# Hybrid transformer block: delta-rule scan, latent attention, seven-product MLP, gated embedding

A Trainium2 kernel in Tile, and a series of changes to it. Each change is traced through the code, then its result is given.

The kernel runs one block over 1024 tokens as named steps listed in `STEPS`, followed by a static loop of MLP up-products, a static loop of 56 MLP down-products and a gate over eight token blocks. The large SBUF tiles come from the pool `slots`, whose tags `u`, `m`, `g`, `w` and `r` have 16, 8, 14, 7 and 3 slots, and `HOMES` assigns names to tags; PSUM tiles share eight banks by the tags in `BANKS`. The operands of the large float32 products are split into a high and a low F32R part, and `three` accumulates the products high·high, high·low and low·high. Each down-product's operands are prepared two entries ahead by `down_operands`, and finished PSUM sums are added into or subtracted from the rows `h[b]`. The waits for data between the DMA queues and the five engines are derived from the tiles that each instruction reads and writes.

## The inputs

The reference program's inputs, by name, type and shape:

~~~text
x: float32 [1, 1024, 1024]
p: float32 [1, 1, 1024, 256]
positions: int32 [1, 1024]
mix_norm_w: float32 [1, 1024]
w_in: float32 [1, 1024, 2480]
conv_w: float32 [1, 4, 1536]
A_log: float32 [1, 8]
dt_bias: float32 [1, 8]
gdn_norm_w: float32 [1, 64]
q_norm_w: float32 [1, 256]
w_q_b: float32 [1, 256, 768]
kv_norm_w: float32 [1, 128]
w_kv_b: float32 [1, 128, 1024]
mla_out_norm_w: float32 [1, 512]
w_out: float32 [1, 1024, 1024]
mlp_norm_w: float32 [1, 1024]
w_up: float32 [1, 1024, 4096]
w_down: float32 [1, 4096, 1024]
w_ple_proj: float32 [1, 256, 1024]
ple_post_norm_w: float32 [1, 1024]
ple_gate_norm_w: float32 [1, 1024]
w_ple_gate: float32 [1, 1024, 1024]
final_norm_w: float32 [1024]
~~~

## The kernel

This version passes the check below. Parts that the changes do not touch are left out, as marked.

~~~python
import math
from contextlib import ExitStack, nullcontext
import numpy as np
import concourse.bass as bass
import concourse.tile as tile
from concourse import mybir
from concourse._compat import with_exitstack
from concourse.masks import make_identity
F32 = mybir.dt.float32
F32R = mybir.dt.float32r
BF16 = mybir.dt.bfloat16
I32 = mybir.dt.int32
AF = mybir.ActivationFunctionType
ALU = mybir.AluOpType
AX = mybir.AxisListType
PSUM = bass.MemoryType.PSUM
DRAM = bass.MemoryType.DRAM
P = 128
T = 1024
NB = T // P
D = 1024
KT = D // P
FF = 4096
H = 8
C = 64
EPS = 1e-6
NEG = -1.0e30
ROPE = 32
SLOTS = {'u': 16, 'm': 8, 'g': 14, 'w': 7, 'r': 3}
BANKS = {'a': 4, 'p': 2, 'c': 1, 'o': 1}
HOMES = {'cst': 'r', 'gtmp': 'm', 'R': 'w', 'E': 'g', 'raw': 'r', 'sq': 'r', 'M': 'm', 'T': 'g', 'tw': 'g', 'W': 'm',
        'Uv': 'g', 'S': 'g', 'zq': 'g', 'ot': 'r', 'A': 'g', 'lat': 'u', 'kp': 'r', 'wpr': 'w', 'wph': 'w', 'qpe':
        'm', 'qpr': 'u', 'rw': 'w', 'qk0': 'm', 'qk1': 'm', 'qk2': 'm', 'qk3': 'm', 'pn': 'g', 'phl': 'w', 'oT': 'w',
        'rb': 'r', 'ple': 'g', 'plr': 'g', 'et': 'g', 'yr': 'g', 'xm': 'g', 'qT': 'g', 'kT': 'm', 'vT': 'g', 'rv':
        'm', 'kb': 'g', 'kd': 'g', 'R2': 'g', 'zq1': 'w', 'pth': 'r', 'V': 'u', 'pn0a': 'g', 'pn0b': 'g', 'mixrow':
        'm', 'yr2': 'w', 'xm7': 'm', 'wv1': 'w', 'wv0r': 'm', 'yr6': 'w', 'pn11': 'u', 'pn93': 'w', 'dump': 'g', 'R3':
        'm', 'c00': 'r', 'xm4': 'g', 'T3': 'g', 'xm6': 'r', 'x1': 'r', 'pn71': 'g', 'raw12': 'w', 'pn92': 'm', 'xm5':
        'g', 'pn6a': 'm', 'raw10': 'm', 'wn2': 'w', 'pn91': 'g', 'pn53': 'm', 'pn113': 'r', 'yr1': 'r', 'xm2': 'u',
        'pn8a': 'r', 'W2': 'g', 'raw7': 'm', 'kl2': 'w', 'h0': 'r', 'raw13': 'm', 'pn133': 'u', 'wp1r': 'r', 'qh6':
        'm', 'x3': 'u', 'x2': 'w',
        'fk': 'g', 'us': 'w', 'ts': 'w', 'dR': 'r', 'wu00': 'g', 'wu01': 'g', 'wuX': 'w', 'T52': 'm', 'T34':
        'm', 'T1u': 'm', 'T67': 'm', 'upC': 'r', 'D52': 'g', 'D1': 'g', 'D67': 'g', 'dA': 'w', 'dB': 'm',
        'b11': 'u', 'b22': 'u', 'b21g': 'g', 'b21m': 'm', 'b12g': 'g', 'b12m': 'm', 'uc2_0': 'u', 'uc2_1':
        'u', 'uc2_2': 'u', 'uc2_3': 'u', 'uc4_0': 'u', 'uc4_1': 'u', 'uc4_2': 'u', 'uc4_3': 'u', 'uc3_0': 'u',
        'uc3_1': 'u', 'uc3_2': 'u', 'uc3_3': 'u', 'uc5_0': 'u', 'uc5_1': 'u', 'uc5_2': 'u', 'uc5_3': 'u',
        'uc1_0': 'g', 'uc1_1': 'g', 'uc1_2': 'g', 'uc1_3': 'g', 'uc6_0': 'g', 'uc6_1': 'g', 'uc6_2': 'g',
        'uc6_3': 'g', 'uc7_0': 'g', 'uc7_1': 'g', 'uc7_2': 'g', 'uc7_3': 'g'}
TAGS = {'pc': 'pp', 'acc_m': 'a', 'pt_x': 'aco', 'pg': 'pp', 'pe': 'aco', 'acc_p': 'aac', 'pt_t': 'po', 'pcu': 'co',
        'pk': 'co', 'pw': 'c', 'px': 'o', 'pwt': 'co', 'put': 'co', 'pgr': 'ppco', 'pds': 'po', 'pq': 'cp', 'pav':
        'co', 'pt_y': 'c', 'pt_c': 'pp', 'pt_kp': 'aap', 'pv': 'ao', 'pv_q': 'p', 'pv_n': 'aap', 'pt_qp': 'p', 'ps_s':
        'aac', 'po_a': 'o', 'pt_p': 'p', 'pt_r': 'c', 'pss': 'co', 'pt_e': 'c', 'pe2': 'co', 'po': 'aac', 'po_o':
        'ac', 'pt_m': 'a', 'acc_u': 'p', 'po_d': 'a', 'pt_g': 'co', 'pgt': 'a', 'pm': 'a', 'um2': 'p', 'um4': 'co', 'um5':
        'a', 'um3': 'a', 'um1': 'a', 'um6': 'p', 'um7': 'co', 'dme': 'a', 'dmo': 'ppco'}
ENGS = {'sum': 'v', 'w9': 'v', 'w11': 'v', 'w12': 'v', 'w13': 'v', 'w15': 'v', 'ul': 'p', 'us': 'p', 'rope': 'v', 'yl': 'p', 'os3': 'p', 'os5': 'p', 'w7': 'p', 'dR2': 'v', 'os1': 'v', 'dR1': 'v',
        'wo': 'p', 'w4': 'p', 'w0': 'p', 'yl6_0': 'v', 'fb2': 'v', 'oe4': 'v', 'w10': 'v', 'oe7': 'p', 'wn': 'v',
        'yl4_1': 'p', 'w14': 'v', 'wv1': 'p', 'oe3': 'v', 'yl6_1': 'p', 'yl3_1': 'v', 'wn2': 'v', 'yl3_0': 'v',
        'yl5_1': 'v', 'wo6': 'p', 'oe5': 'p', 'wn1': 'p', 'yl2_0': 'p', 'ms': 'v', 'dR3': 'v', 'wo5': 'v', 'w6': 'v',
        'wo4': 'v', 'yl2_1': 'p', 'wn3': 'v', 'Sd': 'p', 'fb3': 'p', 'yl1_1': 'v', 'yl7_1': 'v', 'w1': 'v', 'dE': 'v',
        'wn0': 'p', 'ms1': 'p', 'zm': 'v', 'w8': 'v', 'zm12': 'p', 'yl5_0': 'v', 'Sd8': 'v', 'Sd9': 'v', 'Sd12': 'v'}
NGRP = 2
STEPS = """
ldx0 ldm0 start ldx2 ldx1 ldx7 ldx3 ldm1 mixcol ldm2 nx0 nx1 ldm3 ldx5 tx0_3 nx2
nx3 tx0_7 ldx4 tx0_0 tx0_1 tx1_6 tx0_5 tx0_4 columns tx1_7 tx1_1 spm0 spm2 nx5 tx0_2 masks
spm3 tx1_0 spm1 tx0_6 tx1_4 nx7 ldx6 tx1_3 tx1_2 tx1_5 misc2 nx4 nx6 tx2_5 misc0 misc1
tx2_0 la00 tx2_2 tx2_1 wl7 tx2_3 misc3 tx2_7 tx2_4 tx2_6 misc6 wl4 misc4 misc5 misc7 gates
la10 ip4 cv4 wl5 ip5 dec0 ssk0_1 dec1 cv5 wl0 wl6 ip7 ssk1_0 wl1 ssk1_1 ip6
cv7 dec3 rotary wl2 ssk3_0 dec2 cv6 ssk0_0 ssk2_1 wl10 ssk2_0 gk1 ssk3_1 cvals ip1 ip0
cv0 la01 gk0 ip2 cv1 cunit uu1 ssq0_0 ssq0_1 gk2 gk3 uu3 wl3 uu0 la11 uu2
sub sub0 ssq1_1 sub1 sub2 sub3 sub4 sub5 sub6 sub7 sub8 wl8 ssq1_0 cv2 sub9 ssq2_1
xout ssq2_0 ip3 cv3 wl13 wl9 ip8 cv8 qout0 rv0_0 rv0_1 kbd2_0 kbd1_0 ga3 qout1 ga2
ssq3_0 tl0 wl11 ip9 cv9 kbd3_0 ip11 ga1 kbd2_1 ga0 tm0 tn0 ip10 wl12 ip12 kbd1_1
rv1_0 tl1 cv10 qout3 kbd0_0 tl2 tl3 tm1 mw0 tn1 mw1 kbd3_1 tm2 tn2 rv1_1 cv11
ip13 ssq3_1 kbd0_1 cv13 tm3 tn3 mw2 rv3_1 mw3 rv3_0 rv2_0 mu0 sc0 qout2 rv2_1 mu3
sc1 mu2 mu1 sc2 wl15 sc3 wl14 ip15 cv12 ip14 cv14 lt0_2 sc4 lt1_0 lt1_1 lt0_0
lt0_1 sc5 cv15 sc6 sc7 wpe wv0 sc8 sc9 sc10 vb1 vb2 vb0 lt1_2 qp1 rq8
sc11 qp0 vb3 sc12 sc13 rkey qp7 vb6 sc14 qp2 wn0 qr00 kn0_1 ol0 vb4 vb5
kn0_0 ol2 ol3 sc15 kp0 qn0_0 ol1 oa0 qp4 qp5 kp3 oa1 ob0 qp6 qp3 qn0_1
qr01 ol6 ro0_0 s0_1 oa2 qr11 qr10 s0_3 vb7 ro0_1 s0_0 s0_2 v0_0 v0_1 v0_2 s1_0
s1_3 s1_1 v0_3 s1_2 ve0 v1_0 v1_1 v1_2 v1_3 kp1 s2_0 v1_4 ob1 v1_5 kp2 v1_6
v1_7 ob2 s2_2 oa3 s2_1 ve1 ol4 oa4 ob3 s2_3 ob4 s3_1 ol5 s3_0 oa6 v2_0
s3_3 v2_1 v2_2 oa5 ob6 s3_2 v2_3 wn1 qn1_0 ro1_0 qn1_1 kn1_1 ve2 v3_0 v3_1 kn1_0
# ... lines 82 to 98 left out
NQK = 96
def f(ap):
    return ap.bitcast(F32)
# ... lines 102 to 113 left out
def hybrid_block(ctx: ExitStack, tc: tile.TileContext, x, p, positions, mix_norm_w, w_in, conv_w,
                 A_log, dt_bias, gdn_norm_w, q_norm_w, w_q_b, kv_norm_w, w_kv_b, mla_out_norm_w,
                 w_out, mlp_norm_w, w_up, w_down, w_ple_proj, ple_post_norm_w, ple_gate_norm_w,
                 w_ple_gate, final_norm_w, out):
    nc = tc.nc
    x, out, p = x[0], out[0], p[0, 0]
    w_in, conv_w, w_q_b, w_kv_b, w_out = w_in[0], conv_w[0], w_q_b[0], w_kv_b[0], w_out[0]
    w_up, w_down, w_ple_proj, w_ple_gate = w_up[0], w_down[0], w_ple_proj[0], w_ple_gate[0]
    const = ctx.enter_context(tc.tile_pool(name="const", bufs=1))
    slots = ctx.enter_context(tc.tile_pool(name="slots", bufs=1))
    sm = ctx.enter_context(tc.tile_pool(name="sm", bufs=2))
    dr = ctx.enter_context(tc.tile_pool(name="dr", bufs=1, space=DRAM))
    psm = ctx.enter_context(tc.tile_pool(name="psm", bufs=8, space=PSUM))
    def slot(tag, name, dt=F32):
        tag = HOMES.get(name, HOMES.get(tag, tag))
        return slots.tile([P, 1024], dt, tag=tag, name=name, bufs=SLOTS[tag])
    def eng(name):
        return nc.gpsimd if ENGS.get(name, ENGS.get(name.rstrip("0123456789_"), "p")) == "p" else nc.vector
    def pp_(name, i=0):
        tag = TAGS[name][i % len(TAGS[name])]
        return psm.tile([P, 512], F32, tag=tag, name=name, bufs=BANKS[tag])
    def ctile(name, shape, dt=F32):
        return const.tile(shape, dt, name=name)
# ... lines 137 to 141 left out
    c_d = dr.tile([T, 416], F32, name="c_d")
    z_d = dr.tile([P, 4, T], F32, name="z_d")
    q_d = dr.tile([P, 4, T], F32, name="q_d")
    a_d = dr.tile([4, P, 1024], F32, name="a_d")
    u_d = dr.tile([4, P, 1024], F32, name="u_d")
    x_d = dr.tile([P, 3, 32, 32], F32, name="x_d")
    y_d = dr.tile([P, 8, T], F32, name="y_d")
    r_d = dr.tile([4, 16, P], F32, name="r_d")
    ep_d = dr.tile([T, D], F32, name="ep_d")
    h_d = dr.tile([NB, P, D], F32, name="h_d")
    i_d = [dr.tile([7, P, 2, 512], F32, name=f"i_d{q}") for q in range(FF // 512)]
    def norm_rows(src, ss_col, rstd_col, n, row, dst, dump=None):
        nc.scalar.activation(out=dst if dump is None else dump, in_=src, func=AF.Square, accum_out=ss_col)
        rsqrt_(rstd_col, ss_col, 1.0 / n)
        nc.vector.scalar_tensor_tensor(out=dst, in0=src, scalar=rstd_col, in1=row,
                                       op0=ALU.mult, op1=ALU.mult)
    def unit_rows(src, ss_col, rstd_col, n, dst, dump=None):
        nc.scalar.activation(out=dst if dump is None else dump, in_=src, func=AF.Square, accum_out=ss_col)
        rsqrt_(rstd_col, ss_col, 1.0 / n)
        nc.vector.tensor_scalar(out=dst, in0=src, scalar1=rstd_col, scalar2=None, op0=ALU.mult)
    def evac_split(src, hi, lo, scale=None):
        if scale is None:
            nc.scalar.copy(out=hi, in_=src)
            nc.vector.tensor_tensor(out=lo, in0=src, in1=f(hi), op=ALU.subtract)
        else:
            nc.scalar.activation(out=hi, in_=src, func=AF.Copy, scale=scale)
            nc.vector.scalar_tensor_tensor(out=lo, in0=src, scalar=scale, in1=f(hi), op0=ALU.mult, op1=ALU.subtract)
    def transpose_split(pt, srcs, hi, lo, scale=None):
        for i, s in enumerate(srcs):
            nc.tensor.transpose(pt[:, i * P:(i + 1) * P], s, ident)
        evac_split(pt[:, :len(srcs) * P], hi, lo, scale)
    def split_w(raw, hi, lo, name):
        nc.scalar.copy(out=hi, in_=raw)
        eng(name).tensor_tensor(out=lo, in0=raw, in1=f(hi), op=ALU.subtract)
    def load_rows(w, r0, name, tags="www"):
        raw = slot(tags[0], name + "r")
        nc.sync.dma_start(out=raw, in_=w[r0:r0 + P])
        hi, lo = slot(tags[1], name + "h", F32R), slot(tags[2], name + "l", F32R)
        split_w(raw, hi, lo, name)
        return hi, lo
    def load_cols(w, c0, name, tags="www"):
        raw = slot(tags[0], name + "r")
        nc.sync.dma_start(out=raw.rearrange("q (k c) -> q k c", k=KT),
                          in_=w[:, c0:c0 + P].rearrange("(k q) c -> q k c", q=P))
        hi, lo = slot(tags[1], name + "h", F32R), slot(tags[2], name + "l", F32R)
        split_w(raw, hi, lo, name)
        return hi, lo
    def three(outp, ah, al, bh, bl, first, last):
        nc.tensor.matmul(outp, ah, bh, start=first, stop=False)
        nc.tensor.matmul(outp, ah, bl, start=False, stop=False)
        nc.tensor.matmul(outp, al, bh, start=False, stop=last)
    def hl(t):
        return t[:, 0:512], t[:, 512:1024]
    def at_block(tiles, k, b):
        t = tiles[k, b // 4]
        o_ = (b % 4) * P
        return t[:, o_:o_ + P], t[:, 512 + o_:512 + o_ + P]
    def channel_out(acc, hi, lo, act, by_half=False):
        for gs in (((0,), (1,)) if by_half else ((0, 1),)):
            for k in range(KT):
                ks = slice(k * P, (k + 1) * P)
                for g in gs:
# ... lines 204 to 206 left out
                for g in gs:
                    nc.tensor.matmul(acc[g], lo[:, ks], act[k, g][:, 0:512], start=False, stop=(k == KT - 1))
    steps, done = {}, set()
    def step(name, *needs):
        def add(fn):
            steps[name] = (needs, fn)
            return fn
        return add
# ... lines 215 to 222 left out
    cnrow, colT = ctile("cnrow", [P, 384]), ctile("colT", [P, P])
    mixc = ctile("mixc", [P, KT])
    identb, cmask = ctile("identb", [P, P], BF16), ctile("cmask", [P, P], BF16)
    cos_t, sin_t = ctile("cos_t", [P, NB, 16]), ctile("sin_t", [P, NB, 16])
# ... lines 227 to 230 left out
    kp_d = dr.tile([2 * ROPE, T], F32R, name="kp_d")
    cU = ctile("cU", [P, 2, 1, 32])
    @step("start")
    def _():
        nc.gpsimd.memset(half_neg, -0.5)
        make_identity(nc, ident)
    @step("mixcol", "start")
    def _():
        mr = tile_("mixrow", "g")[0:KT, 0:P]
        nc.scalar.dma_start(out=mr, in_=mix_norm_w[0].rearrange("(k p) -> k p", p=P))
        pm = pp_("pm")
        nc.tensor.transpose(pm[:, 0:KT], mr, ident[0:KT, 0:KT])
        nc.scalar.copy(out=mixc, in_=pm[:, 0:KT])
    @step("masks", "start")
    def _():
        nc.gpsimd.memset(triU, 1.0)
        nc.gpsimd.affine_select(out=triU, in_=triU, compare_op=ALU.is_ge, fill=0.0, base=0,
                                pattern=[[1, P]], channel_multiplier=-1)
        nc.gpsimd.memset(triU[0:C, C:P], 0.0)
        nc.gpsimd.memset(striL, 1.0)
        nc.gpsimd.affine_select(out=striL, in_=striL, compare_op=ALU.is_gt, fill=0.0, base=0,
                                pattern=[[-1, P]], channel_multiplier=1)
        nc.gpsimd.memset(striL[C:P, 0:C], 0.0)
        nc.gpsimd.tensor_copy(out=m2[0:C], in_=triU[0:C, 0:C])
        nc.gpsimd.tensor_copy(out=m2[C:P], in_=triU[C:P, C:P])
        nc.gpsimd.memset(ones, 1.0)
        nc.gpsimd.memset(half_pos, 0.5)
        for pr in range(4):
            nc.gpsimd.memset(sums[pr], 0.0)
        nc.gpsimd.tensor_copy(out=identb, in_=ident)
        nc.gpsimd.memset(cmask, 0.0)
        nc.gpsimd.affine_select(out=cmask, in_=cmask, compare_op=ALU.is_ge, fill=NEG, base=0,
                                pattern=[[-1, P]], channel_multiplier=1)
# ... lines 264 to 268 left out
    def _():
        cols, par1, posi, alrow, dtrow = setup_parts()[:5]
        for i in range(2):
            nc.gpsimd.memset(par1[i], 0.0)
            nc.gpsimd.memset(par1[i][i * C:(i + 1) * C], 1.0)
        nc.gpsimd.memset(cols, 0.0)
        nc.sync.dma_start(out=cols[0:48], in_=conv_w.rearrange("k (m p) -> (k m) p", p=P))
        nc.sync.dma_start(out=cols[48:52], in_=mla_out_norm_w[0].rearrange("(k p) -> k p", p=P))
        for i in range(2):
            nc.sync.dma_start(out=cols[52:53, i * C:(i + 1) * C], in_=gdn_norm_w)
        nc.sync.dma_start(out=cols[64:64 + KT], in_=mlp_norm_w[0].rearrange("(k p) -> k p", p=P))
        nc.sync.dma_start(out=posi.bitcast(I32), in_=positions[0].rearrange("(b p) -> b p", p=P))
        nc.vector.tensor_copy(out=cols[96:96 + NB], in_=posi.bitcast(I32))
        nc.gpsimd.dma_start(out=alrow, in_=A_log[0].partition_broadcast(P))
        nc.gpsimd.dma_start(out=dtrow, in_=dt_bias[0].partition_broadcast(P))
        nc.gpsimd.dma_start(out=cnrow[:, 0:256], in_=q_norm_w[0].partition_broadcast(P))
        nc.gpsimd.dma_start(out=cnrow[:, 256:384], in_=kv_norm_w[0].partition_broadcast(P))
        pc = pp_("pc")
        nc.tensor.transpose(pc[:, :P], cols, ident)
        nc.scalar.copy(out=colT, in_=pc[:, :P])
    def cw(m, k):
        return colT[:, k * 12 + m:k * 12 + m + 1]
# ... lines 291 to 313 left out
    def tok_group(b):
        return next(i for i, (b0, b1) in enumerate(groups) if b0 <= b < b1)
    for b in range(NB):
        @step(f"ldx{b}")
        def _(b=b):
            nc.sync.dma_start(out=tile_(f"x{b}", "g"), in_=x[b * P:(b + 1) * P])
        @step(f"nx{b}", "start", f"ldx{b}")
        def _(b=b):
            xt = tl[f"x{b}"]
            unit_rows(xt, ssx[:, b:b + 1], rsx[:, b:b + 1], D, xt, tile_("dump", "g"))
        @step(f"misc{b}", "columns", *(f"tx{tok_group(b)}_{k}" for k in range(KT)), *(f"spm{kk}" for kk in range(4)))
        def _(b=b):
            misc(b)
    for kk in range(4):
        @step(f"ldm{kk}")
        def _(kk=kk):
            nc.sync.dma_start(out=tile_(f"mwr{kk}", "g")[:, :864].rearrange("q (k c) -> q k c", k=2),
                              in_=w_in[kk * 256:(kk + 1) * 256, 2048:2480].rearrange("(k q) c -> q k c", q=P))
        @step(f"spm{kk}", f"ldm{kk}")
        def _(kk=kk):
            misc_split(kk)
# ... lines 335 to 337 left out
            def _(b0=b0, b1=b1, k=k):
                g = b0 // 4
                uT[k, g] = tile_(f"uT{k}_{g}", "u", F32R)
                ts = slice((b0 % 4) * P, (b0 % 4) * P + (b1 - b0) * P)
                transpose_split(pp_("pt_x", k), [tl[f"x{b}"][:, k * P:(k + 1) * P] for b in range(b0, b1)],
                                *(t[:, ts] for t in hl(uT[k, g])), mixc[:, k:k + 1])
    def gt(name):
        return ctile(name, [P, 4, 2, 2, 4])
    def fl(t):
        return t.rearrange("q a e b r -> q (a e b r)")
    def at(t, b):
        return t[:, b // 2, :, b % 2, :].rearrange("q e r -> q r e")
# ... lines 350 to 360 left out
        def gtt(i):
            return gtmp[:, i * 64:(i + 1) * 64]
# ... lines 363 to 401 left out
    def decay(bp):
        R = slot("R", f"R{bp}")
        Rv = R.rearrange("q (u i) -> q u i", i=C)
        gsl = g_f[:, bp * 16:(bp + 1) * 16]
        eng(f"dR{bp}").tensor_tensor(out=Rv, in0=m2.unsqueeze(1).to_broadcast([P, 16, C]),
                                in1=gsl.unsqueeze(2).to_broadcast([P, 16, C]), op=ALU.mult)
        e = tile_(f"E{bp}", "E")
# ... lines 409 to 412 left out
        ev = e.rearrange("q (u i) -> q u i", i=C)
        eng(f"dE{bp}").tensor_tensor(out=ev, in0=ev, in1=m2.unsqueeze(1).to_broadcast([P, 16, C]), op=ALU.mult)
    @step("rotary", "columns")
    def _():
# ... lines 417 to 422 left out
        MAGIC = 1.5 * 2.0 ** 23
        for mult in (4096.0, 1.0):
            nc.vector.tensor_scalar(out=r_n, in0=r_a, scalar1=1.0 / (2.0 * math.pi * mult), scalar2=None, op0=ALU.mult)
            nc.vector.tensor_scalar(out=r_n, in0=r_n, scalar1=MAGIC, scalar2=None, op0=ALU.add)
            nc.vector.tensor_scalar(out=r_n, in0=r_n, scalar1=MAGIC, scalar2=None, op0=ALU.subtract)
            for part in two_pi_parts(mult, 11, 4):
                nc.vector.scalar_tensor_tensor(out=r_a, in0=r_n, scalar=-part, in1=r_a, op0=ALU.mult, op1=ALU.add)
        LIM = 3.1415925
# ... lines 431 to 439 left out
    for m in range(16):
        @step(f"wl{m}")
        def _(m=m):
            wq_[m] = load_cols(w_in, m * P if m < 12 else 1536 + (m - 12) * P, f"w{m}")
        @step(f"ip{m}", f"wl{m}", "columns", *(f"tx{g}_{k}" for g in range(len(groups)) for k in range(KT)))
        def _(m=m):
            hi, lo = wq_[m]
            acc = [pp_("acc_p") for _ in range(2)]
            channel_out(acc, hi, lo, uT)
            raw = slot("raw", f"raw{m}")
            for g in range(2):
                hs = slice(g * 512, (g + 1) * 512)
                if m >= 12:
                    nc.scalar.activation(out=raw[:, hs], in_=acc[g], func=AF.Silu)
                else:
                    nc.scalar.copy(out=raw[:, hs], in_=acc[g])
            tl[f"raw{m}"] = raw
        @step(f"cv{m}", f"ip{m}")
        def _(m=m):
            raw = tl[f"raw{m}"]
            if m >= 12:
                eng(f"zm{m}").tensor_scalar(out=raw, in0=raw, scalar1=colT[:, 52:53], scalar2=None, op0=ALU.mult)
                nc.sync.dma_start(out=z_d[:, m - 12], in_=raw)
                return
            cv = tile_(pname[m], pname[m][:2])
            nc.vector.tensor_scalar(out=cv, in0=raw, scalar1=cw(m, 3), scalar2=None, op0=ALU.mult)
            for s in (1, 2, 3):
                nc.vector.scalar_tensor_tensor(out=cv[:, s:], in0=raw[:, :1024 - s], scalar=cw(m, 3 - s),
                                               in1=cv[:, s:], op0=ALU.mult, op1=ALU.add)
            nc.scalar.activation(out=cv, in_=cv, func=AF.Silu)
# ... lines 470 to 487 left out
            def _(pr=pr, g=g):
                sumsq(kT[pr], pr, ss_k, g)
            @step(f"ssq{pr}_{g}", f"cv{pr}", "start")
            def _(pr=pr, g=g):
                sumsq(qT[pr], pr, ss_q, g)
    @step("cvals", "gates", *(f"ssk{pr}_{g}" for pr in range(4) for g in range(2)))
    def _():
        nc.vector.tensor_scalar(out=c_t, in0=ss_k, scalar1=EPS, scalar2=None, op0=ALU.add)
        nc.vector.reciprocal(out=c_t, in_=c_t)
        nc.vector.tensor_tensor(out=c_t, in0=c_t, in1=beta, op=ALU.mult)
        rsqrt_(fl(cnk), fl(ss_k), 1.0, power=0.5)
        nc.vector.tensor_tensor(out=cnk, in0=c_t, in1=cnk, op=ALU.mult)
        nc.vector.tensor_tensor(out=ceG, in0=c_t, in1=eG, op=ALU.mult)
        nc.vector.tensor_scalar(out=negc, in0=c_t, scalar1=-1.0, scalar2=None, op0=ALU.mult)
    @step("cunit", "cvals")
    def _():
        cUf = cU.rearrange("u d a i -> u (d a i)")
        pcu = pp_("pcu")
        nc.tensor.transpose(pcu[0:64, 0:P], fl(c_t), ident)
        for i in range(2):
            nc.vector.tensor_copy(out=cUf[i * 64:(i + 1) * 64], in_=pcu[0:64, i * C:(i + 1) * C])
    @step("rq8", "masks", *(f"ssq{pr}_{g}" for pr in range(4) for g in range(2)))
    def _():
        rsqrt_(fl(rq8), fl(ss_q), 1.0)
        nc.vector.tensor_scalar(out=rq8, in0=rq8, scalar1=0.125, scalar2=None, op0=ALU.mult)
# ... lines 513 to 527 left out
        return t, t.rearrange("u (j i) -> u j i", i=32)
    udv = u_d.rearrange("b (e j) (u i) -> b e j u i", e=2, i=C)
    for bp in range(4):
        @step(f"dec{bp}", "gates")
        def _(bp=bp):
            decay(bp)
        @step(f"gk{bp}", f"dec{bp}", *(f"cv{4 + pr}" for pr in range(4)))
        def _(bp=bp):
            u = slot("M", f"M{bp}")
            gram(bp, kT, u, tl[f"E{bp}"])
            nc.sync.dma_start(out=u_d[bp], in_=u)
        @step(f"uu{bp}", f"gk{bp}")
        def _(bp=bp):
            for par in range(2):
                u0 = par * 64 + bp * 16
                for d in range(2):
                    js = slice(d * 32, (d + 1) * 32)
                    nc.sync.dma_start(out=ux(f"UU{d}")[1][u0:u0 + 16],
                                      in_=udv[bp, par, js, :, js].rearrange("j u i -> u j i"))
        @step(f"ga{bp}", f"gk{bp}", *(f"cv{pr}" for pr in range(4)))
        def _(bp=bp):
            gram(bp, qT, tl[f"E{bp}"], tl[f"E{bp}"])
            nc.sync.dma_start(out=a_d[bp], in_=tl[f"E{bp}"])
    for pr in range(4):
        @step(f"qout{pr}", f"cv{pr}")
        def _(pr=pr):
            nc.sync.dma_start(out=q_d[:, pr], in_=tl[qT[pr]])
    @step("sub", "cunit", *(f"uu{bp}" for bp in range(4)))
    def _():
        for d in range(2):
            (U_, Uv_), (X_, _x) = ux(f"UU{d}"), ux(f"X{d}")
            nc.vector.tensor_tensor(out=Uv_, in0=Uv_, in1=cU[:, d].to_broadcast([P, 32, 32]), op=ALU.mult)
            nc.scalar.mul(out=X_, in_=U_, mul=-1.0)
            nc.gpsimd.memset(X_[:, 0:1024:33], 1.0)
        tile_("sub_t", "g")
    def substitute(j):
        w = 31 - j
        for d in range(2):
            Uv_, Xv_ = ux(f"UU{d}")[1], ux(f"X{d}")[1]
            tv = tl["sub_t"][:, d * 256:d * 256 + j * w].rearrange("u (r i) -> u r i", r=j)
            nc.vector.tensor_tensor(out=tv, in0=Xv_[:, 0:j, j:j + 1].to_broadcast([P, j, w]),
                                 in1=Uv_[:, j:j + 1, j + 1:32].to_broadcast([P, j, w]), op=ALU.mult)
            nc.vector.tensor_tensor(out=Xv_[:, 0:j, j + 1:32], in0=Xv_[:, 0:j, j + 1:32], in1=tv, op=ALU.subtract)
    for i in range(10):
        @step(f"sub{i}", "sub" if i == 0 else f"sub{i - 1}")
        def _(i=i):
            for j in range(1 + 3 * i, 4 + 3 * i):
                substitute(j)
    @step("xout", "sub9")
    def _():
        for d in range(2):
            nc.sync.dma_start(out=x_d[:, d], in_=tl[f"X{d}"])
        nc.vector.tensor_copy(out=ux("UU0")[1], in_=ux("X0")[1].rearrange("u r i -> u i r"))
        nc.sync.dma_start(out=x_d[:, 2], in_=tl["UU0"])
    def scaled_tokens(pt, g, pr, dst, sc):
# ... lines 583 to 592 left out
            def _(pr=pr, g=g):
                scaled_tokens(four_blocks(tl[vT[pr]], g), g, pr, "rv", cnk)
            @step(f"kbd{pr}_{g}", "cvals", f"cv{4 + pr}")
            def _(pr=pr, g=g):
                pt = four_blocks(tl[kT[pr]], g)
                scaled_tokens(pt, g, pr, "kb", ceG)
                scaled_tokens(pt, g, pr, "kd", eD)
# ... lines 600 to 630 left out
    def t_merge2(bp):
# ... lines 632 to 639 left out
        for par in range(2):
            rs = slice(par * C, par * C + 32)
            nc.scalar.copy(out=uv[rs, :, 32:64], in_=pxv[rs])
    def make_w(bp):
        tv = tl[f"T{bp}"].rearrange("q (e b r i) -> q e b r i", e=2, b=2, r=4)
# ... lines 645 to 658 left out
    def make_u(bp):
# ... lines 660 to 662 left out
        for e in range(2):
            put = pp_("put", e)
            pv_ = put.rearrange("q (b r d) -> q b r d", b=2, r=4)
            for bb in range(2):
                for pr in range(4):
                    for par in range(2):
                        rows = slice(par * C, (par + 1) * C)
                        nc.tensor.matmul(pv_[rows, bb, pr], tv[rows, e, bb, pr], rvv[rows, bb, pr, e],
                                         start=True, stop=True)
            nc.scalar.copy(out=u_[:, e * 512:(e + 1) * 512], in_=put)
        Uv[bp] = u_.rearrange("q (e b r d) -> q e b r d", e=2, b=2, r=4)
    for bp in range(4):
# ... lines 675 to 680 left out
    def scan_chunk(t):
# ... lines 682 to 684 left out
        S = states[t]
        rows = slice(par * C, (par + 1) * C)
        more = t + 1 < 2 * NB
        if more:
            Sn = tile_(f"S{t // 4}", "S")[:, (t % 4) * 256:(t % 4 + 1) * 256].rearrange("q (r d) -> q r d", r=4)
            states.append(Sn)
            Sd = sm.tile([P, 4, C], F32, tag="Sd", name="Sd")
        pairs = [range(i, i + 4 // NGRP) for i in range(0, 4, 4 // NGRP)]
        if t > 0:
            for i, prs in enumerate(pairs):
                rs = slice(prs[0], prs[-1] + 1)
                if more:
                    eng(f"Sd{t}").tensor_tensor(out=Sd[:, rs], in0=S[:, rs],
                                                in1=sdS[:, par, bp, bb, rs].unsqueeze(2).to_broadcast([P, len(prs), C]),
                                                op=ALU.mult)
                pgr = [pp_("pgr", 2 * i + e).rearrange("q (x r d) -> q x r d", x=2, r=4)[:, 0] for e in range(2)]
# ... lines 701 to 731 left out
    def out_a(b):
# ... lines 733 to 761 left out
        so = sm.tile([P, 4, H], F32, tag="so", name="so", bufs=3)
# ... lines 763 to 783 left out
    cT = {}
    def rope(dst, src, b0, nb, nh, w, en=nc.vector):
        wv = w[:, :nb * nh * 16].rearrange("q (b h d) -> q b h d", b=nb, h=nh)
        sh = [P, nb, nh, 16]
# ... lines 788 to 812 left out
    def _():
        krs, rw = setup_parts()[6:8]
        kr = krs.rearrange("q (b h d) -> q b h d", b=NB, h=1)
        rope(kr, kpe.unsqueeze(2), 0, NB, 1, rw)
        kp = tile_("kp", "kp", F32R)
        for g in range(2):
            pt = pp_("pt_kp")
            for i in range(4):
                nc.tensor.transpose(pt[0:ROPE, i * P:(i + 1) * P], kr[:, 4 * g + i, 0], ident)
            gs = slice(g * 512, (g + 1) * 512)
            nc.scalar.copy(out=kp[0:ROPE, gs], in_=pt[0:ROPE])
            nc.vector.tensor_tensor(out=kp[ROPE:2 * ROPE, gs], in0=pt[0:ROPE], in1=f(kp[0:ROPE, gs]), op=ALU.subtract)
        nc.gpsimd.dma_start(out=kp_d, in_=kp[0:2 * ROPE])
# ... lines 826 to 863 left out
    def value_w(v):
        wt_["v", v] = load_part([wkv3[:, 4 * v:4 * v + 4, C:2 * C]], f"wv{v}")
    @step("wpe")
    def _():
        wt_["pe"] = load_part([w_[:, :, C:NQK] for w_ in wq3], "wpe")
# ... lines 869 to 877 left out
    SC = float(np.float32(NQK) ** np.float32(-0.5))
    def evac_q(src, hi, lo):
        nc.scalar.activation(out=hi, in_=src, func=AF.Copy, scale=SC)
        nc.vector.scalar_tensor_tensor(out=lo, in0=src, scalar=SC, in1=f(hi), op0=ALU.mult, op1=ALU.subtract)
    def qk_tile(n, part, hh):
        return tile_(f"{n}{part}{hh}", f"qk{hh // 2}", F32R)
# ... lines 884 to 911 left out
    def scores_block(u, i):
# ... lines 913 to 919 left out
        st = sm.tile([P, 4], F32, tag="stat", name="stat", bufs=8)
# ... lines 921 to 963 left out
    def finish_a(pr):
# ... lines 965 to 970 left out
        rs_ = sm.tile([16, P], F32, tag="rs_", name="rs_", bufs=1)
# ... lines 972 to 1011 left out
    def _():
        ple["row"] = slot("ple", "rowp")
        nc.gpsimd.dma_start(out=ple["row"], in_=ple_post_norm_w[0].partition_broadcast(P))
        ple["w"] = [load_rows(w_ple_proj, k * P, f"wp{k}", ("plr", "ple", "ple")) for k in range(2)]
# ... lines 1016 to 1020 left out
    def ple_out(b):
# ... lines 1022 to 1025 left out
        ss = sm.tile([P, 4], F32, tag="se", name="se", bufs=2)
# ... lines 1027 to 1082 left out
    uc, fk = {}, {}
    def split_sum(t, s_, name="sum"):
        nc.scalar.copy(out=t[:, 0:512], in_=s_)
        eng(name).tensor_tensor(out=t[:, 512:1024], in0=s_, in1=f(t[:, 0:512]), op=ALU.subtract)
    def uc_split(i, k, s_, name="sum"):
        uc[i, k] = slot("uc", f"uc{i}_{k}", F32R)
        split_sum(uc[i, k], s_, name)
# ... lines 1090 to 1094 left out
    def first_half(k):
# ... lines 1096 to 1101 left out
        nc.scalar.activation(out=f21, in_=pt, func=AF.Copy, scale=wc)
        s4 = slot("us", f"us{k}")[:, 0:512]
        nc.vector.tensor_tensor(out=s4, in0=f21, in1=f11, op=ALU.subtract)
        uc_split(4, k, s4, "ul4")
    def second_half(k):
        f11, f21 = hl(fk[k])
        f22, s3 = hl(slot("us", f"us{k}"))
        pt, wc = tr_h(1, k + 4)
        nc.scalar.activation(out=f22, in_=pt, func=AF.Copy, scale=wc)
        uc_split(5, k, f22)
        pt, wc = tr_h(1, k)
        nc.vector.scalar_tensor_tensor(out=s3, in0=pt, scalar=wc, in1=f22, op0=ALU.mult, op1=ALU.subtract)
        uc_split(3, k, s3)
        s1, s6 = hl(slot("us", f"us{k}"))
        nc.vector.scalar_tensor_tensor(out=s6, in0=pt, scalar=wc, in1=f11, op0=ALU.mult, op1=ALU.add)
        eng("us1").tensor_tensor(out=s1, in0=f11, in1=f22, op=ALU.add)
        uc_split(1, k, s1)
        uc_split(6, k, s6)
        eng("us7").tensor_tensor(out=f21, in0=f21, in1=f22, op=ALU.add)
        uc_split(7, k, f21)
    @step("rsy", "fb3")
    def _():
        rsqrt_(rsy, ssy, 1.0 / 512)
# ... lines 1125 to 1136 left out
    NP_ = FF // 256
# ... lines 1138 to 1145 left out
    def up_operands(pr):
        X, Y = wu.pop(pr)
# ... lines 1148 to 1150 left out
        x, y_ = v(X), v(Y)
        s_, lo, hi = slot("ts", "ts52"), slot("T52", "t52l", F32R), slot("T52", "t52h", F32R)
        nc.vector.tensor_tensor(out=s_, in0=X, in1=Y, op=ALU.add)
        nc.scalar.copy(out=hi, in_=s_)
        nc.vector.tensor_tensor(out=lo, in0=s_, in1=f(hi), op=ALU.subtract)
        ops[2], ops[5] = ((v(hi)[:, :, i], v(lo)[:, :, i]) for i in (1, 0))
        lo, hi = slot("T34", "t34l", F32R), slot("T34", "t34h", F32R)
        lv, hv = (t.rearrange("q (i k c) -> q i k c", i=2, k=4) for t in (lo, hi))
        for n, i, src_ in ((4, 0, y_[:, :, 1]), (3, 1, x[:, :, 0])):
            nc.scalar.copy(out=hv[:, i], in_=src_)
            nc.vector.tensor_tensor(out=lv[:, i], in0=src_, in1=f(hv[:, i]), op=ALU.subtract)
            ops[n] = hv[:, i], lv[:, i]
        s_, t1 = slot("ts", "ts1")[:, 0:512], slot("T1u", "t1", F32R)
# ... lines 1164 to 1166 left out
        ops[1] = t1v[:, 0], t1v[:, 1]
        s_, lo, hi = slot("ts", "ts67"), slot("T67", "t67l", F32R), slot("T67", "t67h", F32R)
        sv, lv, hv = (t.rearrange("q (i k c) -> q i k c", i=2, k=4) for t in (s_, lo, hi))
        nc.vector.tensor_tensor(out=sv[:, 0], in0=x[:, :, 1], in1=x[:, :, 0], op=ALU.subtract)
        nc.vector.tensor_tensor(out=sv[:, 1], in0=y_[:, :, 0], in1=y_[:, :, 1], op=ALU.subtract)
        nc.scalar.copy(out=hi, in_=s_)
        nc.vector.tensor_tensor(out=lo, in0=s_, in1=f(hi), op=ALU.subtract)
        ops[6], ops[7] = ((hv[:, i], lv[:, i]) for i in range(2))
        return ops
# ... lines 1176 to 1180 left out
    def up_pair(pr, ops):
        Ca, Cb = slot("upC", "Ca"), slot("upC", "Cb")
        c11, c12 = hl(Ca)
        c21, c22 = hl(Cb)
        tt = nc.vector.tensor_tensor
        m2_, m4 = pp_("um2"), pp_("um4")
        up_product(ops, 2, m2_)
        up_product(ops, 4, m4)
        nc.scalar.copy(out=c11, in_=m4)
        tt(out=c21, in0=m2_, in1=c11, op=ALU.add)
        m5 = pp_("um5")
        up_product(ops, 5, m5)
        tt(out=c11, in0=c11, in1=m5, op=ALU.subtract)
        m3 = pp_("um3")
        up_product(ops, 3, m3)
        nc.scalar.copy(out=c12, in_=m3)
        tt(out=c12, in0=m5, in1=c12, op=ALU.add)
        m1 = pp_("um1")
        up_product(ops, 1, m1)
        nc.scalar.copy(out=c22, in_=m1)
        tt(out=c22, in0=c22, in1=m2_, op=ALU.subtract)
        tt(out=c22, in0=m3, in1=c22, op=ALU.add)
        tt(out=c11, in0=m1, in1=c11, op=ALU.add)
        m6 = pp_("um6")
        up_product(ops, 6, m6)
        tt(out=c22, in0=m6, in1=c22, op=ALU.add)
        nc.scalar.activation(out=Cb, in_=Cb, func=AF.Relu)
        nc.scalar.activation(out=Cb, in_=Cb, func=AF.Square)
        m7 = pp_("um7")
        up_product(ops, 7, m7)
        tt(out=c11, in0=m7, in1=c11, op=ALU.add)
        nc.scalar.activation(out=Ca, in_=Ca, func=AF.Relu)
        nc.scalar.activation(out=Ca, in_=Ca, func=AF.Square)
        def put(i, t):
            nc.sync.dma_start(out=i_d[pr // 2][i - 1, :, pr % 2], in_=t)
        put(4, c22)
        put(3, c11)
        D52 = slot("D52", "D52")
        tt(out=D52, in0=Ca, in1=Cb, op=ALU.add)
        put(2, D52[:, 512:1024])
        put(5, D52[:, 0:512])
        D1 = slot("D1", "D1")[:, 0:512]
        tt(out=D1, in0=c11, in1=c22, op=ALU.add)
        put(1, D1)
        D67 = slot("D67", "D67")
        tt(out=D67[:, 0:512], in0=c12, in1=c11, op=ALU.subtract)
        put(6, D67[:, 0:512])
        tt(out=D67[:, 512:1024], in0=c21, in1=c22, op=ALU.subtract)
        put(7, D67[:, 512:1024])
    step("wu0")(lambda: get_up(0))
# ... lines 1231 to 1233 left out
    def _():
        uops[0] = up_operands(0)
    for name in STEPS.split():
# ... lines 1237 to 1239 left out
        done.add(name)
    assert len(done) == len(steps), set(steps) - done
    bw = {}
    def get_dn(ij, q):
# ... lines 1244 to 1249 left out
        return bw[ij, q]
    down = {2: (None, 11, None), 4: (ALU.subtract, 21, 11), 1: (ALU.add, 11, 22), 7: (ALU.add, 21, 22),
            5: (None, 22, None), 3: (ALU.subtract, 12, 22), 6: (ALU.add, 11, 12)}
    goes = {2: ((1, 0, 1), (1, 1, -1)), 4: ((0, 0, 1), (1, 0, 1)), 1: ((0, 0, 1), (1, 1, 1)), 7: ((0, 0, 1),),
            5: ((0, 0, -1), (0, 1, 1)), 3: ((0, 1, 1), (1, 1, 1)), 6: ((1, 1, 1),)}
    def down_operands(i, q):
        raw, al, ah = slot("dR", "dar"), slot("dA", "dal", F32R), slot("dA", "dah", F32R)
        with tc.issue_after(sent[-1]) if sent else nullcontext():
            d_ = nc.sync.dma_start(out=raw.rearrange("c (p n) -> c p n", p=2), in_=i_d[q][i - 1])
            s_ = get_dn(down[i][1], q)
            s2 = get_dn(down[i][2], q) if down[i][2] else None
        sent.append(d_.ins)
        nc.scalar.copy(out=ah, in_=raw)
        nc.vector.tensor_tensor(out=al, in0=raw, in1=f(ah), op=ALU.subtract)
        bl, bh = slot("dB", "dbl", F32R), slot("dB", "dbh", F32R)
        if s2 is not None:
            raw = slot("dR", "dbs")
            nc.vector.tensor_tensor(out=raw, in0=s_, in1=s2, op=down[i][0])
            s_ = raw
        nc.scalar.copy(out=bh, in_=s_)
        nc.vector.tensor_tensor(out=bl, in0=s_, in1=f(bh), op=ALU.subtract)
        return ah, al, bh, bl
    sent = []
    NQ = NP_ // 2
    order = [(i, q) for i in (2, 4, 1, 7, 5, 3, 6) for q in range(NQ)]
    for pr in range(NP_):
        get_up(pr + 2)
        if pr + 1 < NP_:
            uops[pr + 1] = up_operands(pr + 1)
        if pr == NP_ - 1:
            pend = [down_operands(*order[n]) for n in range(2)]
        up_pair(pr, uops[pr])
    wg = {}
    banks = {}
    for n, (i, q) in enumerate(order):
        if n == 42:
            rowg, rowf = slot("u", "rowg"), slot("u", "rowf")
            nc.gpsimd.dma_start(out=rowg, in_=ple_gate_norm_w[0].partition_broadcast(P))
            nc.gpsimd.dma_start(out=rowf, in_=final_norm_w.partition_broadcast(P))
        if n in (44, 47, 49, 51, 53):
            k = len(wg)
            wg[k] = load_rows(w_ple_gate, k * P, f"wg{k}", "uuu")
        if n + 2 < len(order):
            pend.append(down_operands(*order[n + 2]))
        if 2 <= n < 6:
            for b in (2 * n - 4, 2 * n - 3):
                h[b] = slot("g", f"hb{b}")
                with tc.issue_after(sent[-1]):
                    nc.sync.dma_start(out=h[b], in_=h_d[b])
        ah, al, bh, bl = pend.pop(0)
        if q == 0:
            odd = (2, 4, 1, 7, 5, 3, 6).index(i) % 2
            banks = [pp_("dmo" if odd else "dme", j) for j in range(4)]
        for p_ in range(2):
            rs = slice(p_ * 512, (p_ + 1) * 512)
            for tb in range(4):
                ts = slice(p_ * 512 + tb * P, p_ * 512 + (tb + 1) * P)
                three(banks[tb], ah[:, ts], al[:, ts], bh[:, rs], bl[:, rs], q == 0 and p_ == 0,
                      q == NQ - 1 and p_ == 1)
        if q == NQ - 1:
            for tb in range(4):
                for th, oh, sign in goes[i]:
                    hv = h[4 * th + tb][:, oh * 512:(oh + 1) * 512]
                    nc.vector.tensor_tensor(out=hv, in0=hv, in1=banks[tb], op=ALU.add if sign > 0 else ALU.subtract)
    stg = ctile("stg", [P, NB, 4])
    for k in range(5, KT):
        wg[k] = load_rows(w_ple_gate, k * P, f"wg{k}", "wuu" if k < 7 else "wmm")
    def gate_in(b):
        xt = slot("g", "xg")
        norm_rows(h[b], stg[:, b, 0:1], stg[:, b, 1:2], D, rowg, xt)
        gh, gl = slot("g", "gh", F32R), slot("g", "gl", F32R)
        for k2 in range(2):
            ks = slice(k2 * 512, (k2 + 1) * 512)
            transpose_split(pp_("pt_g", k2), [xt[:, (4 * k2 + i) * P:(4 * k2 + i + 1) * P] for i in range(4)],
                            gh[:, ks], gl[:, ks])
        return gh, gl
    stz = ctile("stz", [P, 4])
    gin = {0: gate_in(0)}
    for b in range(NB):
        bs = slice(b * P, (b + 1) * P)
        if b + 1 < NB:
            gin[b + 1] = gate_in(b + 1)
        gh, gl = gin[b]
        et = slot("w", "et5")
        nc.sync.dma_start(out=et, in_=ep_d[bs])
        sg = slot("m", "sg")
        last = b == NB - 1
        hb = h[b]
        for i, (c0, n) in enumerate(((0, 512), (512, 256), (768, 256)) if last else ((0, 512), (512, 512))):
            hs = slice(c0, c0 + n)
            pgt = pp_("pgt")[:, :n]
            for k in range(KT):
                ks = slice(k * P, (k + 1) * P)
                three(pgt, gh[:, ks], gl[:, ks], wg[k][0][:, hs], wg[k][1][:, hs], k == 0, k == KT - 1)
            nc.scalar.activation(out=sg[:, hs], in_=pgt, func=AF.Sigmoid)
            nc.vector.tensor_tensor(out=et[:, hs], in0=et[:, hs], in1=sg[:, hs], op=ALU.mult)
            nc.vector.tensor_tensor(out=hb[:, hs], in0=hb[:, hs], in1=et[:, hs], op=ALU.add)
            if last:
                nc.scalar.activation(out=sg[:, hs], in_=hb[:, hs], func=AF.Square, accum_out=stz[:, i:i + 1])
                nc.vector.tensor_tensor(out=hb[:, hs], in0=hb[:, hs], in1=rowf[:, hs], op=ALU.mult)
                nc.gpsimd.tensor_scalar(out=stz[:, 3:4], in0=stz[:, i:i + 1], scalar1=1.0 / D,
                                        scalar2=stz[:, 3:4] if i else EPS, op0=ALU.mult, op1=ALU.add)
        if not last:
            norm_rows(hb, stg[:, b, 2:3], stg[:, b, 3:4], D, rowf, sg)
            nc.sync.dma_start(out=out[bs], in_=sg)
    nc.gpsimd.tensor_tensor(out=stz[:, 3:4], in0=stz[:, 3:4], in1=half_neg[:, 0:1], op=ALU.pow)
# ... lines 1356 to 1359 left out
_INS = ['x', 'p', 'positions', 'mix_norm_w', 'w_in', 'conv_w', 'A_log', 'dt_bias', 'gdn_norm_w', 'q_norm_w',
        'w_q_b', 'kv_norm_w', 'w_kv_b', 'mla_out_norm_w', 'w_out', 'mlp_norm_w', 'w_up', 'w_down', 'w_ple_proj',
        'ple_post_norm_w', 'ple_gate_norm_w', 'w_ple_gate', 'final_norm_w']
_OUTS = [((1, 1024, 1024), 'float32')]
def kernel(**inputs):
# ... lines 1365 to 1371 left out
    for name in _INS:
        a = _np.ascontiguousarray(inputs[name])
        arrays[f"in_{name}"] = a
        args.append(nc.dram_tensor(f"in_{name}", a.shape, _mybir.dt.from_np(a.dtype), kind="ExternalInput").ap())
    for i, (shape, dtype) in enumerate(_OUTS):
        dt = _mybir.dt.from_np(_np.dtype(dtype))
        args.append(nc.dram_tensor(f"out_{i}", shape, dt, kind="ExternalOutput").ap())
# ... lines 1379 to 1383 left out
~~~

## The check

Each version is built for the chip and then run in the instruction-level simulator with its race detector on. The run must end, and the outputs must be finite and agree with the reference within bounds. A version can fail by a data race (a PSUM bank conflict among them), a semaphore race, a deadlock, NaN or inf, wrong values, a read of memory that it has not written, or a refusal by the build. The simulator fills memory that was never written with NaN and refuses most reads of bytes that still belong to an earlier tile. Tile gives a tile its slot at its first write; tiles of one tag take their slots in the order in which the code first writes them, while other ready work may be reordered; a deadlock over slots is found when the kernel is built.

## Change 1, to the kernel above

~~~diff
--- before.py
+++ after.py
@@ -1280,9 +1280,16 @@
             pend = [down_operands(*order[n]) for n in range(2)]
         up_pair(pr, uops[pr])
     wg = {}
+    def load_gate(k):
+        lo = slot("u", f"wg{k}l", F32R)
+        nc.sync.dma_start(out=f(lo), in_=w_ple_gate[k * P:(k + 1) * P])
+        hi = slot("u", f"wg{k}h", F32R)
+        nc.scalar.copy(out=hi, in_=f(lo))
+        eng(f"wg{k}").tensor_tensor(out=lo, in0=f(lo), in1=f(hi), op=ALU.subtract)
+        wg[k] = hi, lo
     banks = {}
     for n, (i, q) in enumerate(order):
-        if n == 42:
+        if n == 4:
             rowg, rowf = slot("u", "rowg"), slot("u", "rowf")
             nc.gpsimd.dma_start(out=rowg, in_=ple_gate_norm_w[0].partition_broadcast(P))
             nc.gpsimd.dma_start(out=rowf, in_=final_norm_w.partition_broadcast(P))
~~~

The change defines an uncalled helper `load_gate` and moves the allocation and loads of `rowg` and `rowf` in the down loop from `n == 42` to `n == 4`. Two things are to be checked: whether the 16 slots of tag `u` can hold `rowg` and `rowf` beside every `b11` and `b22` tile still in use, and whether both rows stay intact until `gate_in` and the final norm read them.

`NP_ = FF // 256` is 16, so `NQ` is 8. `get_dn` returns `bw[ij, q]`, and `HOMES` puts `b11` and `b22` in `'u'`: eight tiles each. By `order` and `down`, `11` is last read in entries 48–55 and `22` is read in entries 16–47. At `n == 4` entries 0–5 hold six `11` slots, and `rowg` and `rowf` take two. Entries 6 and 7 make ten, and entries 16–21 add six `22` tiles: 16 of 16. Entry 22 needs the seventh `22` tile.

None of the sixteen can leave. Entry 22's `dbs` is computed from that tile, and tag `r` is first written in code order, so the `dbs` tiles of entries 40 and 48, whose writes make the earliest final reads of `22` and `11`, stay behind it. The rows are read by `gate_in` and the final norm on `h[b]`, which needs the sums of `i` = 1, hence entry 22. The circle closes and the build deadlocks.

No other printed line writes the rows, and `load_gate` is never called, so their contents are not what breaks.

Verdict: it deadlocks.

Result: the version deadlocked.

~~~text
DeadlockException: Deadlock detected!
Tile b22m_10979 (needed by I-10980, InstDMACopy from kernel.py::1247) is waiting for a slot of tag 'u' of pool 'slots' (bufs=16); all of that tag's slots are held by b11g_10037, b11g_10049, b11g_10183, b11g_10223, b11g_10259, b11g_10299, b11m_10343, b11m_10383, b22g_10739, b22g_10777, b22g_10823, b22g_10865, b22g_10903, b22g_10941, rowf_10336, rowg_10335.
If the tiles on a line above must be live at the same time, raise bufs= for their tag or give some of them another tag.
  line 1386, in kernel: with _tile.TileContext(nc, schedule_with_timeline_sim=True) as tc:
~~~

## Change 2, to the kernel above

~~~diff
--- before.py
+++ after.py
@@ -51,7 +51,7 @@
         'aac', 'po_a': 'o', 'pt_p': 'p', 'pt_r': 'c', 'pss': 'co', 'pt_e': 'c', 'pe2': 'co', 'po': 'aac', 'po_o':
         'ac', 'pt_m': 'a', 'acc_u': 'p', 'po_d': 'a', 'pt_g': 'co', 'pgt': 'a', 'pm': 'a', 'um2': 'p', 'um4': 'co', 'um5':
         'a', 'um3': 'a', 'um1': 'a', 'um6': 'p', 'um7': 'co', 'dme': 'a', 'dmo': 'ppco'}
-ENGS = {'sum': 'v', 'w9': 'v', 'w11': 'v', 'w12': 'v', 'w13': 'v', 'w15': 'v', 'ul': 'p', 'us': 'p', 'rope': 'v', 'yl': 'p', 'os3': 'p', 'os5': 'p', 'w7': 'p', 'dR2': 'v', 'os1': 'v', 'dR1': 'v',
+ENGS = {'sum': 'v', 'ul': 'p', 'us': 'p', 'rope': 'v', 'yl': 'p', 'os3': 'p', 'os5': 'p', 'w7': 'p', 'w13': 'p', 'dR2': 'v', 'os1': 'v', 'dR1': 'v',
         'wo': 'p', 'w4': 'p', 'w0': 'p', 'yl6_0': 'v', 'fb2': 'v', 'oe4': 'v', 'w10': 'v', 'oe7': 'p', 'wn': 'v',
         'yl4_1': 'p', 'w14': 'v', 'wv1': 'p', 'oe3': 'v', 'yl6_1': 'p', 'yl3_1': 'v', 'wn2': 'v', 'yl3_0': 'v',
         'yl5_1': 'v', 'wo6': 'p', 'oe5': 'p', 'wn1': 'p', 'yl2_0': 'p', 'ms': 'v', 'dR3': 'v', 'wo5': 'v', 'w6': 'v',
@@ -1279,16 +1279,8 @@
         if pr == NP_ - 1:
             pend = [down_operands(*order[n]) for n in range(2)]
         up_pair(pr, uops[pr])
-    wg = {}
     banks = {}
     for n, (i, q) in enumerate(order):
-        if n == 42:
-            rowg, rowf = slot("u", "rowg"), slot("u", "rowf")
-            nc.gpsimd.dma_start(out=rowg, in_=ple_gate_norm_w[0].partition_broadcast(P))
-            nc.gpsimd.dma_start(out=rowf, in_=final_norm_w.partition_broadcast(P))
-        if n in (44, 47, 49, 51, 53):
-            k = len(wg)
-            wg[k] = load_rows(w_ple_gate, k * P, f"wg{k}", "uuu")
         if n + 2 < len(order):
             pend.append(down_operands(*order[n + 2]))
         if 2 <= n < 6:
@@ -1312,8 +1304,10 @@
                     hv = h[4 * th + tb][:, oh * 512:(oh + 1) * 512]
                     nc.vector.tensor_tensor(out=hv, in0=hv, in1=banks[tb], op=ALU.add if sign > 0 else ALU.subtract)
     stg = ctile("stg", [P, NB, 4])
-    for k in range(5, KT):
-        wg[k] = load_rows(w_ple_gate, k * P, f"wg{k}", "wuu" if k < 7 else "wmm")
+    rowg, rowf = slot("u", "rowg"), slot("u", "rowf")
+    nc.gpsimd.dma_start(out=rowg, in_=ple_gate_norm_w[0].partition_broadcast(P))
+    nc.gpsimd.dma_start(out=rowf, in_=final_norm_w.partition_broadcast(P))
+    wg = [load_rows(w_ple_gate, k * P, f"wg{k}", "wuu" if k < 7 else "wmm") for k in range(KT)]
     def gate_in(b):
         xt = slot("g", "xg")
         norm_rows(h[b], stg[:, b, 0:1], stg[:, b, 1:2], D, rowg, xt)
~~~

The change sends the low-half subtraction for `w9`, `w11`, `w12`, `w13` and `w15` to GpSimd, and loads `rowg`, `rowf` and all eight gate weights after the down loop. Two things are to be checked: whether every operand of `split_w` for those names is one GpSimd may access, and whether tags `u`, `w` and `m` have slots for `rowg`, `rowf` and all of `wg`.

For `w9`, `w11`, `w12` and `w15` the lookup in `eng` finds no key, strips the digits to `w`, finds none again and takes the default `"p"`; `w13` has `'p'`. `split_w` reads `raw` and `f(hi)` and writes `lo`. All three come from `slot`, whose pool is opened without `space=PSUM`. The Trainium skill's PSUM page bars GpSimd from PSUM alone, so these SBUF operands are allowed. The subtraction waits for the load and for `nc.scalar.copy(out=hi, in_=raw)`, and the matmuls on `lo` wait for it.

`rowg` and `rowf` take two `u` slots and `"wuu"` for `k < 7` takes 14: 16 of 16, with no later claim of `u`. The previous holders, `b11` and `b22`, are last read in entries 48–55 and 40–47, and those reads need none of the new tiles, so every slot comes free. `wg[7]` takes two of eight `m` slots, leaving six for each `sg`. Each raw takes one `w` slot until its copy and subtraction end. The list `wg` has all eight indices that the gate matmuls use.

Verdict: it passes the check.

Result: the version passed the check.

## Change 3, to the kernel above

~~~diff
--- before.py
+++ after.py
@@ -1312,8 +1312,10 @@
                     hv = h[4 * th + tb][:, oh * 512:(oh + 1) * 512]
                     nc.vector.tensor_tensor(out=hv, in0=hv, in1=banks[tb], op=ALU.add if sign > 0 else ALU.subtract)
     stg = ctile("stg", [P, NB, 4])
-    for k in range(5, KT):
-        wg[k] = load_rows(w_ple_gate, k * P, f"wg{k}", "wuu" if k < 7 else "wmm")
+    rowg, rowf = slot("u", "rowg"), slot("u", "rowf")
+    nc.gpsimd.dma_start(out=rowg, in_=ple_gate_norm_w[0].partition_broadcast(P))
+    nc.gpsimd.dma_start(out=rowf, in_=final_norm_w.partition_broadcast(P))
+    wg = [load_rows(w_ple_gate, k * P, f"wg{k}", "wuu" if k < 7 else "wmm") for k in range(KT)]
     def gate_in(b):
         xt = slot("g", "xg")
         norm_rows(h[b], stg[:, b, 0:1], stg[:, b, 1:2], D, rowg, xt)
~~~

The change loads `rowg`, `rowf` and all eight gate weights after the down loop, keeping the loads at `n == 42` and the five in-loop `load_rows` calls. Two things are to be checked: whether the `u` slots of the earlier copies are released before the later tiles need them, and whether `gate_in` and the gate matmuls read only fully written tiles through the rebound `rowg`, `rowf` and `wg`.

At `n == 42` entries 0–43 are issued, so eight `b11`, four `b22` and two rows make 14 of 16 `u` slots. At `n == 44` it is eight, two, two rows and three for `"uuu"`: 15. At 47, 49, 51 and 53 the unread `b11` tiles number seven, five, three and one, giving 14 each time, even if every row and earlier weight is kept. After the loop no `b11` or `b22` read is left. The first `rowg` and `rowf` have only their DMA writes as accessors, and the five in-loop weights only their load, copy and subtraction. A slot is released when its accessors end, so all free themselves before two rows and 14 `"wuu"` tiles claim 16.

`gate_in` is defined after the rebinding and is called later, so its `rowg` is the second tile; the final norm likewise uses the second `rowf`. Each is filled by a full `partition_broadcast(P)` load. `wg` is then a list of eight pairs, each written over [P, 1024] by copy and subtraction. The reads wait for those writes, so only written bytes are used.

Verdict: it passes the check.

Result: the version passed the check.

## Change 4, to the kernel above

~~~diff
--- before.py
+++ after.py
@@ -51,7 +51,7 @@
         'aac', 'po_a': 'o', 'pt_p': 'p', 'pt_r': 'c', 'pss': 'co', 'pt_e': 'c', 'pe2': 'co', 'po': 'aac', 'po_o':
         'ac', 'pt_m': 'a', 'acc_u': 'p', 'po_d': 'a', 'pt_g': 'co', 'pgt': 'a', 'pm': 'a', 'um2': 'p', 'um4': 'co', 'um5':
         'a', 'um3': 'a', 'um1': 'a', 'um6': 'p', 'um7': 'co', 'dme': 'a', 'dmo': 'ppco'}
-ENGS = {'sum': 'v', 'w9': 'v', 'w11': 'v', 'w12': 'v', 'w13': 'v', 'w15': 'v', 'ul': 'p', 'us': 'p', 'rope': 'v', 'yl': 'p', 'os3': 'p', 'os5': 'p', 'w7': 'p', 'dR2': 'v', 'os1': 'v', 'dR1': 'v',
+ENGS = {'sum': 'v', 'ul': 'p', 'us': 'p', 'rope': 'v', 'yl': 'p', 'os3': 'p', 'os5': 'p', 'w7': 'p', 'w13': 'p', 'dR2': 'v', 'os1': 'v', 'dR1': 'v',
         'wo': 'p', 'w4': 'p', 'w0': 'p', 'yl6_0': 'v', 'fb2': 'v', 'oe4': 'v', 'w10': 'v', 'oe7': 'p', 'wn': 'v',
         'yl4_1': 'p', 'w14': 'v', 'wv1': 'p', 'oe3': 'v', 'yl6_1': 'p', 'yl3_1': 'v', 'wn2': 'v', 'yl3_0': 'v',
         'yl5_1': 'v', 'wo6': 'p', 'oe5': 'p', 'wn1': 'p', 'yl2_0': 'p', 'ms': 'v', 'dR3': 'v', 'wo5': 'v', 'w6': 'v',
~~~

The change edits `ENGS` alone, so that the low-half subtractions of `w9`, `w11`, `w12`, `w13` and `w15` go to GpSimd instead of the Vector engine. Two things are to be checked: whether the lookup in `eng` yields a valid engine for the names whose entries are removed, and whether `raw`, `hi` and `lo` in `split_w` are all operands that GpSimd may read or write.

`eng` evaluates `ENGS.get(name, ENGS.get(name.rstrip("0123456789_"), "p"))`. With their entries gone, `w9`, `w11`, `w12` and `w15` fall to the inner lookup of `w`. The dictionary has `wo`, `wn` and numbered keys but no `w`, so the result is `"p"`, and `w13` names `'p'` itself. Each comparison with `"p"` is true and yields `nc.gpsimd`, a valid engine with `tensor_tensor`.

`load_cols` takes `raw`, `hi` and `lo` from `slot`, hence from the pool `slots`, which has no `space=PSUM`. The Trainium skill's PSUM page says that GpSimd has no access to PSUM; here all three operands are SBUF tiles of [P, 1024], read and written at matching partitions and columns. The subtraction waits for the `nc.sync` load and the Scalar copy that it reads, and the matmuls of `ip{m}` wait for `lo`. Each weight still claims three of seven `w` slots in the order raw, `hi`, `lo`, and a raw is released after the same copy and subtraction. Only the engine that computes an elementwise difference is different.

Verdict: it passes the check.

Result: the version passed the check.
